# Hybrid delta-rule and sliding-window attention layer with mixture of experts

A Trainium2 kernel in raw Bass, and a series of changes to it. Each change is traced through the code, then its result is given.

The kernel runs one layer in a hand-synchronised program with a separate instruction stream per engine: SP loads inputs and weights, GpSimd builds constants and masks, and TensorE, VectorE and ScalarE share the arithmetic through eight PSUM banks. The attention part is unrolled in the order that ORDER lists, with semaphores marking each hand-over. The expert part is a runtime loop over n_blocks blocks of 64 token slots; the block count and the expert of each block after the first are read from the table nbl. SP streams each block's weights into slots of store, of which slots 0 to 3 exist twice, and the counters wgu_used, wdn_used and ld_slot hold loads and matmuls apart. A Tally counts the increments that one engine gives to a semaphore, and its step also makes that engine wait for its own increment.

## The inputs

The reference program's inputs, by name, type and shape:

~~~text
x: float32 [1, 256, 1024]
norm1_w: float32 [1, 1024]
w_in: float32 [1, 1024, 3592]
conv_w: float32 [1, 4, 1536]
a_log: float32 [1, 4]
dt_bias: float32 [1, 4]
gdn_norm_w: float32 [1, 128]
q_norm_w: float32 [1, 64]
k_norm_w: float32 [1, 64]
rel_bias: float32 [32, 8]
w_out: float32 [1, 1024, 1024]
norm2_w: float32 [1, 1024]
w_router: float32 [1, 1024, 32]
b_router: float32 [1, 32]
w_gate_up: float32 [1, 32, 1024, 2048]
b_gate_up: float32 [1, 32, 2048]
w_down: float32 [1, 32, 1024, 1024]
b_down: float32 [1, 32, 1024]
~~~

## The kernel

This version passes the check below. Parts that the changes do not touch are left out, as marked.

~~~python
import math
from contextlib import ExitStack
import concourse.bass as bass
import numpy as np
from concourse import mybir
ALU = mybir.AluOpType
ACT = mybir.ActivationFunctionType
AX_X = mybir.AxisListType.X
F32 = mybir.dt.float32
I32 = mybir.dt.int32
U32 = mybir.dt.uint32
P = 128
EPS = 1e-6
HG, DK = 4, 128
HS, DH = 8, 64
CONV_K = 4
BRANCHES = ((128, 1), (512, 4), (2048, 16))
REL_BUCKETS, REL_MAX_DIST = 32, 2048
N_EXP, TOP_K = 32, 4
LIMIT, ALPHA = 7.0, 1.702
SLOTS = 64
MASKED = -1e30
ABSENT = 1024.0
# ... lines 24 to 36 left out
RING = [1, 0, *range(2, 12), "f0", "f1", "f2", "f3"]
LATE_UNITS = {12: 4, 13: 7, 14: 4}
def attention_order():
    text = ("z7 01 11 z8 02 12 z9 03 13 z10 04 14 n0 z11 f0 f1 05 15 f2 f3 06 16 S0 z12 07 17 S1 08 y13 09 "
            "z13 0A T0 y14 0B O0 T1 0C O1 z14 1K S2 18 S3 T2 0M O2 19 T3 0N S4 0D O3 1A W0 T4 X0 S5 1B O4 W1 1C "
            "X1 1M T5 A0 O5 W2 1N W3 R0 1D L0 G0 X2 X3 A1 B0 C0 R1 L1 G1")
    names = {str(i): i for i in range(10)} | {"A": 10, "B": 11, "C": 12, "D": 13, "K": "K", "M": "M", "N": "N"}
    return [("gdn", int(w[0]), names[w[1]]) if w[0] in "01" else (w[0], int(w[1:]), None)
            for w in text.split()]
ORDER = attention_order()
PE_STAGES = {1, 2, 3, 4, 5, 6, 7, "K", 8, 9, 10, 11, 12, 13}
DVE_STAGES = PE_STAGES | {"M", "N"}
ACT_STAGES = {3, 4, 5, 7, 8, 9, "M", "N"}
# ... lines 50 to 53 left out
def stage_counts(stages):
    n, out = 0, {}
    for kind, t, s in ORDER:
        if kind == "gdn":
            n += s in stages
            out[t, s] = n
    return out
PE_DONE, DVE_DONE, ACT_DONE = (stage_counts(x) for x in (PE_STAGES, DVE_STAGES, ACT_STAGES))
GDN_SEQ = [(t, s) for kind, t, s in ORDER if kind == "gdn"]
def evacuated(user):
    return (RING + list(LATE_UNITS)).index(user) + 1
def z_bank(user):
    return LATE_UNITS[user] if user in LATE_UNITS else 5 + RING.index(user) % 3
class Tally:
    def __init__(self, eng, sem):
        self.eng, self.sem, self.n = eng, sem, 0
    def mark(self, ins):
        ins.then_inc(self.sem, 1)
        self.n += 1
    def step(self, ins):
        self.mark(ins)
        self.eng.wait_ge(self.sem, self.n)
def hybrid_layer(nc, x, norm1_w, w_in, conv_w, a_log, dt_bias, gdn_norm_w, q_norm_w, k_norm_w,
                 rel_bias, w_out, norm2_w, w_router, b_router, w_gate_up, b_gate_up, w_down,
                 b_down, dist_table, out):
    S, D = x.shape[1], x.shape[2]
    T = S // P
    KT = D // P
    C_GDN = 3 * HG * DK
    C_GATE, C_BA = C_GDN, C_GDN + HG * DK
    C_SWA = C_BA + 2 * HG
    MAXB = N_EXP + (S * TOP_K - N_EXP) // SLOTS + 1
    assert T == 2 and D == 1024 and w_in.shape[2] == C_SWA + 3 * HS * DH
    NB_MAX = MAXB - 1
    TW = S + P
    with ExitStack() as ctx:
        def sb(name, shape, dt=F32):
            return ctx.enter_context(nc.sbuf_tensor(name, shape, dt))
        def sem(name):
            return ctx.enter_context(nc.semaphore(name))
        SLOT = 2048
        ZPAD, ZSWA, MATS = 12 * (S + 4), 3 * T * 512, 6 * 512
        store = sb("store", [P, 4 * SLOT + ZPAD + ZSWA + MATS + 8 * SLOT])
        REST = 4 * SLOT + ZPAD + ZSWA + MATS
# ... lines 98 to 118 left out
        iota_e = sb("iota_e", [P, N_EXP])
        iota_b = sb("iota_b", [N_EXP, MAXB])
        col = sb("col", [P, 64])
        ba = sb("ba", [P, T, 2 * HG])
        gd = sb("gd", [P, 12, T, HG])
        wba = sb("wba", [P, KT, 2 * HG])
        brt = sb("brt", [P, N_EXP])
        own = sb("own", [N_EXP, MAXB])
        cw = sb("cw", [P, CONV_K, 12])
        nrm = sb("nrm", [P, 8, 32])
        rel = sb("rel", [REL_BUCKETS + 1, HS])
        parity = sb("parity", [1, MAXB], I32)
        nbl = sb("nbl", [1, 64], I32)
        xn, hn = arena1, arena1
        xnT, hnT = arena2, arena2
        mix_gdn, mix_swa = arena2[:, 0:HG], conv[:, 2 * HG:3 * HG]
        ug = arena1[:, 0, :].rearrange("p (t n) -> p t n", t=T)
        a1m = arena1[:].rearrange("p t d -> p (t d)").rearrange("p (m n) -> p m n", n=512)
        zpm = store[:, 4 * SLOT:4 * SLOT + 6 * 512].rearrange("p (m n) -> p m n", n=512)
        MAT = [dict(N=mats[:, 3 * t + 0], L=mats[:, 3 * t + 1], A=mats[:, 3 * t + 2],
                    D=zpm[:, 3 * t + 0], E=zpm[:, 3 * t + 1], F=zpm[:, 3 * t + 2],
                    G=a1m[:, 2 * t], H=a1m[:, 2 * t + 1], I=zswa[:, t], V=zswa[:, 2 + t])
# ... lines 141 to 152 left out
        SGT = qk[:, 1, 0:S]
        SEL = qk[:, 1, S:S + T * SLOTS].rearrange("p (t s) -> p t s", t=T)
        oh_cur = qk[0:N_EXP, 1, S + T * SLOTS:S + T * SLOTS + SLOTS]
        SG = qk[:, 2, 0:T * 2 * SLOTS].rearrange("p (t s) -> p t s", t=T)
        RM = qk[:, 2, 256:256 + T * MAXB].rearrange("p (t b) -> p t b", t=T)
        GB = qk[:, 2, 256 + T * MAXB:256 + 2 * T * MAXB].rearrange("p (t b) -> p t b", t=T)
# ... lines 159 to 168 left out
        gates = [qk[:, 2, 32 * t:32 * t + 32] for t in range(T)]
        oh, ohr, since = r3[0:N_EXP, 0:MAXB], r3[0:N_EXP, 64:64 + MAXB], r3[0:N_EXP, 128:128 + MAXB]
        rmT, gT = late[0:N_EXP, S:2 * S], late[0:N_EXP, 2 * S:3 * S]
        more, end, beg = (col[0:N_EXP, c:c + 1] for c in (24, 25, 26))
        bank = [ctx.enter_context(nc.psum_tensor(f"bank{i}", [P, 512], F32)) for i in range(8)]
        swa_s = [bank[5], bank[6]]
        fd_dram = nc.dram_tensor("bias_by_distance", [HS, P, TW], F32, kind="Internal").ap()
        ld_x, ld_nw, ld_ba, ld_small, ld_rel = (sem(n) for n in ("ld_x", "ld_nw", "ld_ba", "ld_small", "ld_rel"))
        ld_win = [sem(f"ld_win{i}") for i in range(4)]
        ld_wout, ld_nw2, ld_wr, ld_moe = sem("ld_wout"), sem("ld_nw2"), sem("ld_wr"), sem("ld_moe")
        ld_slot = [sem(f"ld_slot{i}") for i in range(12)]
        st_dist, ld_bias, st_out = sem("st_dist"), sem("ld_bias"), sem("st_out")
        consts, rel_one = sem("consts"), sem("rel_one")
        dve_step, act_step, pool_step = sem("dve_step"), sem("act_step"), sem("pool_step")
        x_sq, xn_ready, xT_psum, xnT_ready = sem("x_sq"), sem("xn_ready"), sem("xT_psum"), sem("xnT_ready")
# ... lines 184 to 199 left out
        cnt_psum, nb_ready, end_psum, rm_ready, rt_psum, rt_ready, tab_psum, tab_ready = (
            sem(n) for n in ("cnt_psum", "nb_ready", "end_psum", "rm_ready", "rt_psum", "rt_ready", "tab_psum",
                             "tab_ready"))
        wgu_used, wdn_used = sem("wgu_used"), sem("wdn_used")
        g_min, sig_ready, act_ready, actT_psum, actT_ready = (
            sem(n) for n in ("g_min", "sig_ready", "act_ready", "actT_psum", "actT_ready"))
# ... lines 206 to 211 left out
        PIECES = [512, 0, 1024, C_SWA, C_SWA + 512, C_SWA + 1024, C_GATE]
        CONV_AT = {1: 4, 2: 6, 3: 0, 4: 2, 5: 8, 6: 10}
        H_BANK = [0, 1, 5, 6]
        def slot_at(slot, odd=0):
            return slot * SLOT + odd * 4 * SLOT if slot < 4 else REST + (slot - 4) * SLOT
        def piece(j):
            at = slot_at(2 * (j % 4))
            return store[:, at:at + 2 * SLOT].rearrange("p (k n) -> p k n", n=512)
        def heads(ap, h=HG):
            return ap.rearrange("p (h n) -> p h n", h=h)
        def wide(cols, n):
            return cols.unsqueeze(2).to_broadcast([cols.shape[0], cols.shape[1], n])
        def each_head(mask):
            return mask.unsqueeze(1).to_broadcast([P, HG, P])
        def expert_tile(e_ap, slot):
            if slot < 8:
                src = w_gate_up[0][e_ap, slot * P:(slot + 1) * P, :]
                return src.rearrange("a p n -> p (a n)")
            s = slot - 8
            src = w_down[0][e_ap, 2 * s * P:2 * (s + 1) * P, :]
            return src.rearrange("a (j p) n -> p (a j) n", p=P)
        def slot_dst(slot, odd=0):
            dst = store[:, bass.ds(slot_at(slot, odd), SLOT)]
            return dst if slot < 8 else dst.rearrange("p (j n) -> p j n", n=D)
        @block.sync
        def _(sp):
            sp.dma_start(hx[:], x[0].rearrange("(t p) d -> p t d", p=P)).then_inc(ld_x, 16)
            sp.dma_start(nw[:], norm1_w.to_broadcast([P, D])).then_inc(ld_nw, 16)
            sp.dma_start(dtab, dist_table).then_inc(ld_rel, 16)
            sp.dma_start(cw_rows, conv_w[0].rearrange("i (c p) -> (i c) p", p=P)).then_inc(ld_rel, 16)
            for j, c0 in enumerate(PIECES):
                if j >= 4:
                    sp.wait_ge(z_psum, 2 * (j - 4) + 3)
                sp.dma_start(piece(j), win[:, :, c0:c0 + 512]).then_inc(ld_win[j % 4], 16)
                if j == 3:
                    sp.wait_ge(dist_ready, 1)
                    sp.dma_start(fd_dram, fdist.unsqueeze(1).to_broadcast([HS, P, TW])).then_inc(st_dist, 16)
                if j == 4:
                    sp.wait_ge(st_dist, 16)
                    sp.dma_start(bias[:], bass.AP(fd_dram.tensor, S - 1 - P, [[TW - 1, P], [P * TW, HS], [1, S]])
                                 ).then_inc(ld_bias, 16)
                    sp.dma_start(wout, w_out[0].rearrange("(k p) n -> p k n", p=P)).then_inc(ld_wout, 16)
            for s in (6, 7, 0, 1, 2, 3, 4, 5):
                j = 3 if s >= 6 else 4 + s // 2
                sp.wait_ge(z_psum, 2 * j + 3)
                sp.dma_start(slot_dst(s), expert_tile(slice(0, 1), s)).then_inc(ld_slot[s], 16)
            sp.wait_ge(xn_ready, T)
            sp.dma_start(nw[:], norm2_w.to_broadcast([P, D])).then_inc(ld_nw2, 16)
            sp.wait_ge(pt_psum, 5)
            sp.dma_start(wr, w_router[0].rearrange("(k p) e -> p k e", p=P)).then_inc(ld_wr, 16)
            sp.wait_ge(s_max, 6)
            sp.dma_start(bgu, b_gate_up[0]).then_inc(ld_moe, 16)
            sp.wait_ge(gdn_dve, DVE_DONE[1, "N"])
            sp.dma_start(bdn, b_down[0]).then_inc(ld_moe, 16)
            sp.wait_ge(h_psum, 2 * T)
            for s in range(8, 12):
                sp.dma_start(slot_dst(s), expert_tile(slice(0, 1), s)).then_inc(ld_slot[s], 16)
            for s in range(4):
                sp.dma_start(slot_dst(s, 1), expert_tile(slice(1, 2), s)).then_inc(ld_slot[s], 16)
            sp.wait_ge(tab_ready, 5)
            sp.wait_ge(consts, 18)
            n_blocks = sp.value_load(nbl[0:1, MAXB:MAXB + 1], min_val=N_EXP, max_val=NB_MAX)
            def load_rest(m, lag, e):
                for s in range(4, 12):
                    if s < 8:
                        sp.wait_ge(wgu_used, 8 * m + (s + 1 - 8 * lag))
                    else:
                        sp.wait_ge(wdn_used, 4 * m + (s - 7 - 4 * lag))
                    sp.dma_start(slot_dst(s), expert_tile(bass.ds(e, 1), s)).then_inc(ld_slot[s], 16)
            with sp.Fori(1, n_blocks - 1) as b:
                e = sp.value_load(nbl[0:1, bass.ds(b + 1, 1)], min_val=0, max_val=N_EXP - 1)
                odd = sp.value_load(parity[0:1, bass.ds(b + 1, 1)], min_val=0, max_val=1)
                loads = sp.snap(16 * b + 16)
                for s in range(4):
                    sp.wait_ge(wgu_used, 8 * b + (s - 7))
                    sp.wait_ge(ld_slot[s], loads)
                    sp.dma_start(slot_dst(s, odd), expert_tile(bass.ds(e, 1), s)).then_inc(ld_slot[s], 16)
                load_rest(b, 1, sp.value_load(nbl[0:1, bass.ds(b, 1)], min_val=0, max_val=N_EXP - 1))
            n_used = sp.value_load(nbl[0:1, MAXB + 1:MAXB + 2], min_val=N_EXP - 2, max_val=NB_MAX - 2)
            load_rest(n_used, 0, sp.value_load(nbl[0:1, bass.ds(n_used + 1, 1)], min_val=0, max_val=N_EXP - 1))
            for t in range(T):
                sp.wait_ge(out_ready, t + 1)
                sp.dma_start(out[0, t * P:(t + 1) * P, :], hx[:, t, :]).then_inc(st_out, 16)
            sp.wait_ge(st_out, 16 * T)
        @block.gpsimd
        def _(pool):
            c = Tally(pool, consts)
            c.mark(pool.memset(ones[:], 1.0))
            c.mark(pool.memset(ident[:], 0.0))
            c.mark(pool.memset(zpad, 0.0))
            c.mark(pool.iota(slot2[:], [[0, 2], [1, SLOTS]], base=0, channel_multiplier=0,
                             allow_small_or_imprecise_dtypes=True))
            c.mark(pool.iota(iota_e[:], [[1, N_EXP]], base=0, channel_multiplier=0,
                             allow_small_or_imprecise_dtypes=True))
            c.mark(pool.iota(iota_b[:], [[1, MAXB]], base=0, channel_multiplier=0,
                             allow_small_or_imprecise_dtypes=True))
            c.mark(pool.iota(col[:, 8:9], [[0, 1]], base=0, channel_multiplier=1,
                             allow_small_or_imprecise_dtypes=True))
            c.mark(pool.memset(m_out[:], -1.0))
            c.mark(pool.iota(parity[:].rearrange("p (h o) -> p h o", o=2), [[0, MAXB // 2], [1, 2]], base=0,
                             channel_multiplier=0))
            c.mark(pool.memset(col[:, 0:1], EPS))
            c.mark(pool.memset(col[:, 1:2], EPS * DK))
            c.step(pool.memset(col[:, 2:3], 1.0))
            c.mark(pool.affine_select(ident[:], ident[:], [[-1, P]], ALU.not_equal, 1.0, base=0,
                                      channel_multiplier=1))
            c.mark(pool.affine_select(ucum[:], ones[:], [[1, P]], ALU.is_ge, 0.0, base=0,
                                      channel_multiplier=-1))
            c.mark(pool.affine_select(ustr[:], ones[:], [[1, P]], ALU.is_gt, 0.0, base=0,
                                      channel_multiplier=-1))
            c.step(pool.affine_select(m_out[:], m_out[:], [[-1, P]], ALU.is_gt, 0.0, base=0,
                                      channel_multiplier=1))
            c.step(pool.affine_select(m_in[:].rearrange("p (b n) -> p b n", n=16),
                                      m_out[:].rearrange("p (b n) -> p b n", n=16),
                                      [[16, P // 16], [0, 16]], ALU.is_ge, 0.0, base=15,
                                      channel_multiplier=-1))
            c.step(pool.tensor_tensor(m_out[:], m_out[:], m_in[:], ALU.subtract))
            em, st = Tally(pool, emask_ready), Tally(pool, pool_step)
            for t in range(T):
                m = MAT[t]
                pool.wait_ge(e_ready, 2 * t + 2)
                pool.wait_ge(dec_act, 3)
                st.step(pool.tensor_tensor(heads(m["L"]), heads(m["N"]), wide(gd[:, 2, t], P), ALU.mult))
                st.step(pool.tensor_tensor(heads(m["N"]), heads(m["L"]), each_head(m_in[:]), ALU.mult))
                st.step(pool.tensor_tensor(heads(m["L"]), heads(m["L"]), each_head(m_out[:]), ALU.mult))
                em.mark(pool.tensor_tensor(heads(m["A"]), heads(m["A"]), each_head(ucum[:]), ALU.mult))
            l2, sq = Tally(pool, l2_sq), Tally(pool, swa_sq)
            for u in range(4):
                pool.wait_ge(silu_ready, u + 1)
                if u >= 2:
                    pool.wait_ge(l2_psum, u - 1)
                c0 = CONV_AT[u + 1]
                v = conv[:, c0:c0 + 2, :].rearrange("p c s -> p (c s)")
                l2.mark(pool.tensor_tensor(sc[:, u % 2], v, v, ALU.mult))
            for u in range(2 * T):
                pool.wait_ge(z_evac, evacuated(u + 7))
                if u < 2:
                    pool.wait_ge(l2_psum, u + 3)
                else:
                    pool.wait_ge(swa_ss, u - 1)
                sq.mark(pool.tensor_tensor(sc[:, u % 2], zswa[:, u], zswa[:, u], ALU.mult))
            pool.wait_ge(s_psum, 6)
            pool.memset(yb, 0.0).then_inc(zeroed, 1)
            pool.memset(SGT, 0.0).then_inc(zeroed, 1)
        @block.scalar
        def _(act):
# ... lines 358 to 362 left out
                     (col[0:DH, 17:18], q_norm_w.rearrange("a d -> d a")),
                     (col[DH:P, 17:18], q_norm_w.rearrange("a d -> d a")),
                     (col[0:DH, 18:19], k_norm_w.rearrange("a d -> d a")),
                     (col[DH:P, 18:19], k_norm_w.rearrange("a d -> d a")),
                     (brt[:], b_router.to_broadcast([P, N_EXP]))]
            for dst, src in small:
                act.dma_start(dst, src).then_inc(ld_small, 16)
            st = Tally(act, act_step)
            act.wait_ge(ld_x, 16)
            act.wait_ge(consts, 12)
            xs = Tally(act, x_sq)
            for t in range(T):
                st.step(act.activation(xn[:, t, :], hx[:, t, :], ACT.Square, accum_out=nrm[:, 0, t:t + 1]))
            xs.mark(act.activation(nrm[:, 1, 0:T], nrm[:, 0, 0:T], ACT.Sqrt, bias=col[:, 0:1], scale=1.0 / D))
            xt = Tally(act, xnT_ready)
            for i in range(2 * T):
                t, q = divmod(i, 2)
                act.wait_ge(xT_psum, i + 1)
                xt.mark(act.copy(xnT[:, 4 * q:4 * q + 4, t * P:(t + 1) * P], heads(bank[i][:])))
            z = Tally(act, z_evac)
            def evac(u):
                act.wait_ge(z_psum, {1: 1, 0: 2}.get(u, u + 1))
                src = bank[z_bank(u)]
                if u == 0:
                    z.mark(act.copy(ba[:], src[:, 0:T * 8].rearrange("p (t n) -> p t n", t=T)))
                elif u <= 6:
                    act.wait_ge(consts, 12)
                    z.mark(act.copy(zpad[:, CONV_AT[u]:CONV_AT[u] + 2, 3:3 + S],
                                    src[:].rearrange("p (c s) -> p c s", c=2)))
                elif u <= 12:
                    z.mark(act.copy(zswa[:, u - 7], src[:]))
                else:
                    z.mark(act.copy(gate[:, u - 13], src[:]))
            def flip(u):
                a, t = divmod(u, T)
                act.wait_ge(qkT_psum, u + 1)
                act.wait_ge(dec_dve, 2)
                z.mark(act.activation(qkT[:, a, :, t * P:(t + 1) * P],
                                      heads(bank[z_bank(f"f{u}")][:]), ACT.Copy,
                                      scale=col[:, 17 + a:18 + a]))
            si = Tally(act, silu_ready)
            def silu(u):
                act.wait_ge(conv_ready, u)
                v = conv[:, CONV_AT[u]:CONV_AT[u] + 2, :]
                si.mark(act.activation(v, v, ACT.Silu))
# ... lines 408 to 435 left out
            for u in range(4):
                act.wait_ge(l2_psum, u + 1)
                q = u >= 2
                st.mark(act.activation(a1m[:, u], bank[u][:], ACT.Ln, bias=col[:, 1:2] if q else col[:, 0:1],
                                       scale=float(DK) if q else 1.0))
            act.wait_ge(act_step, st.n)
            for u in range(4):
# ... lines 443 to 500 left out
                    act.wait_ge(gT_psum, a + 1)
                    Tally(act, gT_ready).mark(act.copy(gT[:, a * P:(a + 1) * P], bank[7][0:N_EXP, a * P:(a + 1) * P]))
            act.wait_ge(gT_psum, T)
            Tally(act, gT_ready).mark(act.copy(gT[:, P:2 * P], bank[7][0:N_EXP, P:2 * P]))
            act.wait_ge(xg_psum, 1)
            xr, yr, sr, gr2 = Tally(act, xg_ready), Tally(act, y_ready), Tally(act, sig_ready), Tally(act, SGT_ready)
            xr.mark(act.copy(xg, bank[6][:]))
            act.wait_ge(zeroed, 2)
            yr.mark(act.copy(yb[:, 0:1], yb[:, 0:1]))
            act.wait_ge(tab_ready, 5)
            n_blocks = act.value_load(nbl[0:1, MAXB:MAXB + 1], min_val=N_EXP, max_val=NB_MAX)
            with act.Fori(0, n_blocks) as b:
                act.wait_ge(g_min, b + 1)
                act.activation(sg, gt, ACT.Sigmoid, scale=ALPHA).then_inc(sig_ready, 1)
                act.wait_ge(SGT_psum, b + 1)
                act.copy(SGT, bank[7][:, 0:S]).then_inc(SGT_ready, 1)
                act.wait_ge(xg_psum, b + 2)
                act.copy(xg, bank[6][:]).then_inc(xg_ready, 1)
                act.wait_ge(wdn_used, 4 * b + 4)
                act.copy(yb, bank[7][:]).then_inc(y_ready, 1)
        @block.vector
        def _(dve):
# ... lines 523 to 526 left out
            st.step(dve.reciprocal(nrm[:, 1, 2:4], nrm[:, 1, 0:2]))
            xr = Tally(dve, xn_ready)
            for t in range(T):
                xr.mark(dve.scalar_tensor_tensor(out=xn[:, t, :], in0=hx[:, t, :], scalar=nrm[:, 1, 2 + t:3 + t],
                                                 in1=nw[:], op0=ALU.mult, op1=ALU.mult))
            dve.wait_ge(dist_psum, 1)
            Tally(dve, dist_ready).mark(dve.tensor_copy(fdist, bank[4][0:HS, 0:TW]))
            cwr = Tally(dve, cw_ready)
            cwr.step(dve.tensor_copy(cw[:].rearrange("p i c -> p (i c)"), bank[4][:, TW:TW + CONV_K * 12]))
            dve.wait_ge(consts, 18)
            st.mark(dve.tensor_scalar(own[:], iota_b[:], col[0:N_EXP, 8:9], None, ALU.is_equal))
            dd = Tally(dve, dec_dve)
            dve.wait_ge(z_evac, evacuated(0))
            dve.wait_ge(ld_small, 16 * 8)
            dd.step(dve.tensor_tensor(gd[:, 3], ba[:, :, HG:2 * HG],
                                      gd[:, 1, 0].unsqueeze(1).to_broadcast([P, T, HG]), ALU.add))
            dd.step(dve.tensor_scalar(col[:, 17:18], col[:, 17:18], DH ** -0.5, None, ALU.mult))
            st.step(dve.tensor_scalar(gd[:, 9], gd[:, 3], 0.0, None, ALU.max))
            dve.wait_ge(dec_act, 2)
            st.step(dve.tensor_tensor(gd[:, 9], gd[:, 9], gd[:, 4], ALU.add))
            gr = Tally(dve, g_ready)
            for t in range(T):
                gr.step(dve.scalar_tensor_tensor(out=gd[:, 9, t], in0=gd[:, 9, t], scalar=-1.0,
                                                 in1=gd[:, 0, 0], op0=ALU.mult, op1=ALU.mult))
            ur = Tally(dve, ug_ready)
            dve.wait_ge(xT_psum, 2 * T)
            dve.wait_ge(consts, 18)
            for t in range(T):
                for h in range(HG):
                    ur.mark(dve.tensor_scalar(ug[:, t, h * P:(h + 1) * P], ucum[:], gd[:, 9, t, h:h + 1], None,
                                              ALU.mult))
            gp = Tally(dve, gap_ready)
            dve.wait_ge(gc_psum, 1)
            st.step(dve.tensor_copy(gd[:, 5], bank[4][:, 0:8].rearrange("p (t h) -> p t h", t=T)))
            gp.mark(dve.tensor_tensor(gd[:, 6], bank[4][:, 8:16].rearrange("p (t h) -> p t h", t=T), gd[:, 5],
                                      ALU.subtract))
# ... lines 563 to 571 left out
            for u in range(1, 7):
                dve.wait_ge(z_evac, evacuated(u))
                pair = (CONV_AT[u], CONV_AT[u] + 1)
                for c in pair:
                    st.mark(dve.tensor_scalar(conv[:, c, :], zpad[:, c, 0:S], cw[:, 0, c:c + 1], None, ALU.mult))
                for i in range(1, CONV_K):
                    for c in pair:
                        dve.wait_ge(dve_step, st.n - 1)
                        ins = dve.scalar_tensor_tensor(out=conv[:, c, :], in0=zpad[:, c, i:i + S],
                                                       scalar=cw[:, i, c:c + 1], in1=conv[:, c, :],
                                                       op0=ALU.mult, op1=ALU.add)
                        if c == pair[1] and i == CONV_K - 1:
                            cr.mark(ins)
# ... lines 585 to 598 left out
            for kind, a, s in ORDER:
# ... lines 600 to 616 left out
                if kind == "A":
                    for hf in range(2):
                        dve.wait_ge(h_psum, 2 * a + hf + 1)
                        v = hx[:, a, hf * 512:(hf + 1) * 512]
                        hr.mark(dve.tensor_tensor(v, bank[H_BANK[2 * a + hf]][:], v, ALU.add))
                    continue
                if kind == "R":
# ... lines 624 to 650 left out
                if kind == "gdn":
                    t, m = a, MAT[a]
                    X, Y, Z = bank[2 * t], bank[2 * t + 1], bank[4]
# ... lines 654 to 706 left out
                    elif s == 13:
                        gdn.mark(dve.tensor_scalar(mix_gdn[:, :, t * P:(t + 1) * P], heads(X[:]), col[:, 16:17],
                                                   None, ALU.mult))
                    continue
                g = a
                n = 4 if g < 2 else 2
                if kind == "S":
# ... lines 714 to 717 left out
                    for r in range(2):
# ... lines 719 to 721 left out
                        else:
                            o_ = heads(sc[:, g % 2], 4)[:, r:4:2, :]
                            i_ = swa_s[r][:, 0:S].rearrange("p (h j) -> p h j", h=2)
                            b_ = bias[:, 4 * g + r:4 * g + 4:2, P:2 * P]
                        st.step(dve.tensor_tensor(o_, i_, b_, ALU.add))
                    c0 = 8 * (g % 2)
                    st.step(dve.reduce_max(nrm[:, 4, c0:c0 + n], heads(sc[:, g % 2], n), AX_X))
                    sm.mark(dve.tensor_scalar(nrm[:, 4, c0:c0 + n], nrm[:, 4, c0:c0 + n], -1.0, None, ALU.mult))
                elif kind == "T":
                    n_exp += n
# ... lines 732 to 745 left out
            cnt = bank[5][0:N_EXP, 0:1]
            st.step(dve.tensor_scalar(more, cnt, float(SLOTS), None, ALU.is_gt))
            for j in range(2, S // SLOTS):
                ins = dve.scalar_tensor_tensor(out=more, in0=cnt, scalar=float(j * SLOTS), in1=more,
                                               op0=ALU.is_gt, op1=ALU.add)
                (st.step if j < S // SLOTS - 1 else nb.mark)(ins)
            st.step(dve.scalar_tensor_tensor(out=rms, in0=bank[4][:, 0:T * N_EXP], scalar=ABSENT, in1=masks,
                                             op0=ALU.add, op1=ALU.mult))
            rmr = Tally(dve, rm_ready)
            rmr.step(dve.tensor_scalar(rms, rms, -ABSENT, None, ALU.add))
            for t in range(T):
                ins = dve.tensor_scalar(SEL[:, t, :], slot2[:, 0, :], rm[t][:, 0:1], None, ALU.is_equal)
            ins.then_inc(S_ready, 1)
            dve.tensor_copy(oh_cur, own[:, 0:1].to_broadcast([N_EXP, SLOTS])).then_inc(oh_ready, 1)
            dve.wait_ge(end_psum, 1)
            tr = Tally(dve, tab_ready)
            st.step(dve.tensor_scalar(col[0:N_EXP, 25:27], bank[5][0:N_EXP, 1:3], float(N_EXP), None, ALU.add))
            tr.mark(dve.tensor_scalar(nbl[0:1, MAXB:MAXB + 1], bank[5][0:1, 4:5], float(N_EXP), None, ALU.add))
            tr.mark(dve.tensor_scalar(nbl[0:1, MAXB + 1:MAXB + 2], bank[5][0:1, 4:5], float(N_EXP - 2), None,
                                      ALU.add))
            st.mark(dve.tensor_scalar(since, iota_b[:], beg, 1.0, ALU.subtract, ALU.add))
            st.step(dve.tensor_scalar(oh, iota_b[:], beg, None, ALU.is_ge))
            st.step(dve.scalar_tensor_tensor(out=oh, in0=iota_b[:], scalar=end, in1=oh, op0=ALU.is_lt,
                                             op1=ALU.mult))
            rt = Tally(dve, rt_ready)
            rt.step(dve.scalar_tensor_tensor(out=ohr, in0=since, scalar=-float(SLOTS), in1=oh, op0=ALU.mult,
                                             op1=ALU.mult))
            rt.mark(dve.tensor_tensor(oh, oh, own[:], ALU.add))
            dve.wait_ge(rt_psum, 1)
            rt.mark(dve.tensor_copy(rmT, bank[4][0:N_EXP, P:P + S]))
            dve.wait_ge(tab_psum, 1)
            tr.mark(dve.tensor_copy(nbl[0:1, 0:MAXB], bank[4][0:1, 0:MAXB]))
            tr.mark(dve.tensor_copy(RM, bank[7][:, 0:T * MAXB].rearrange("p (t b) -> p t b", t=T)))
            tr.step(dve.tensor_copy(GB, bank[7][:, 128:128 + T * MAXB].rearrange("p (t b) -> p t b", t=T)))
            dve.wait_ge(xgT_psum, 1)
            dve.tensor_copy(xgT, bank[6][:]).then_inc(xgT_ready, 1)
            n_blocks = dve.value_load(nbl[0:1, MAXB:MAXB + 1], min_val=N_EXP, max_val=NB_MAX)
            with dve.Fori(0, n_blocks) as b:
                dve.wait_ge(xg_psum, b + 1)
                for t in range(T):
                    ins = dve.tensor_scalar(SEL[:, t, :], slot2[:, 0, :], RM[:, t, bass.ds(b + 1, 1)], None,
                                            ALU.is_equal)
                ins.then_inc(S_ready, 1)
                for t in range(T):
                    ins = dve.tensor_scalar(SG[:, t, :], slot2[:].rearrange("p a s -> p (a s)"),
                                            RM[:, t, bass.ds(b, 1)], GB[:, t, bass.ds(b, 1)],
                                            ALU.is_equal, ALU.mult)
                ins.then_inc(SG_ready, 1)
                dve.wait_ge(wgu_used, 8 * b + 8)
                dve.tensor_scalar(gt, bank[4][:], LIMIT, None, ALU.min).then_inc(g_min, 1)
                dve.tensor_scalar(up, bank[5][:], LIMIT, -LIMIT, ALU.min, ALU.max).then_inc(dve_step, 1)
                dve.wait_ge(dve_step, 2 * b + (st.n + 1))
                dve.wait_ge(g_min, b + 1)
                dve.scalar_tensor_tensor(out=up, in0=up, scalar=1.0, in1=gt, op0=ALU.add,
                                         op1=ALU.mult).then_inc(dve_step, 1)
                dve.tensor_copy(oh_cur, oh[:, bass.ds(b + 1, 1)].to_broadcast([N_EXP, SLOTS])
                                ).then_inc(oh_ready, 1)
                dve.wait_ge(dve_step, 2 * b + (st.n + 2))
# ... lines 804 to 808 left out
                dve.tensor_copy(xgT, bank[6][:]).then_inc(xgT_ready, 1)
            dve.wait_ge(acc_done, n_blocks + 1)
            for t in range(T):
                for hf in range(2):
                    v = hx[:, t, hf * 512:(hf + 1) * 512]
                    ins = dve.tensor_tensor(v, bank[2 * t + hf][:], v, ALU.add)
                ins.then_inc(out_ready, 1)
        @block.tensor
        def _(pe):
            mm, tp = pe.matmul, pe.transpose
            pe.wait_ge(consts, 18)
            xt = Tally(pe, xT_psum)
            for i in range(2 * T):
                t, q = divmod(i, 2)
                pe.wait_ge(xn_ready, t + 1)
                for k in range(4):
                    ins = tp(bank[i][:, k * P:(k + 1) * P], xn[:, t, (4 * q + k) * P:(4 * q + k + 1) * P],
                             ident[:])
                xt.mark(ins)
            z = Tally(pe, z_psum)
            def ring_bank(user):
                i = RING.index(user)
                if i >= 3:
                    pe.wait_ge(z_evac, i - 2)
                return bank[z_bank(user)]
            def take_shared(step):
                for users, first in ((BANK4, None), (BANK7, ("z", "f2", None))):
                    if step not in users:
                        continue
                    i = users.index(step)
                    kind, a, s = (users[i - 1] if i else first) or ("", 0, None)
                    if kind == "z":
                        pe.wait_ge(z_evac, evacuated(a))
                    elif kind == "gdn":
                        pe.wait_ge(gdn_dve, DVE_DONE[a, s])
                    elif kind:
                        pe.wait_ge(pt_ready if kind == "T" else o_ready, a + 1)
            def unit(u, ks=range(KT)):
                if ks[0]:
                    dst = bank[z_bank(u)]
                elif u in LATE_UNITS:
                    take_shared(("z", u, None))
                    dst = bank[z_bank(u)]
                else:
# ... lines 853 to 896 left out
            def l2_sum(u):
                pe.wait_ge(gap_ready, 3)
                pe.wait_ge(l2_sq, u + 1)
                l2.mark(mm(bank[u][:], ones[:], sc[:, u % 2], start=True, stop=True))
# ... lines 901 to 914 left out
            def project(i, ks):
                t, hf = divmod(i, 2)
                for k in ks:
                    lhsT = mix_gdn[:, k] if k < HG else mix_swa[:, k - HG]
                    last = mm(bank[H_BANK[i]][:], lhsT[:, t * P:(t + 1) * P],
                              wout[:, k, hf * 512:(hf + 1) * 512], start=k == HG, stop=k == HG - 1)
                return last
            def open_mixture(t, halves):
                pe.wait_ge(ld_moe, 32)
                pe.wait_ge(gT_ready, t + 1)
                for hf in halves:
                    mm(bank[2 * t + hf][:], gT[:, t * P:(t + 1) * P], bdn[:, hf * 512:(hf + 1) * 512],
                       start=True, stop=False, skip_group_check=True)
            ht, lp = Tally(pe, hT_psum), Tally(pe, lg_psum)
            for kind, a, s in ORDER:
# ... lines 930 to 987 left out
                if kind == "gdn":
                    t, m = a, MAT[a]
                    X, Y, Z = bank[2 * t], bank[2 * t + 1], bank[4]
# ... lines 991 to 999 left out
                    def product(dst, lhsT, rhs, start=True, stop=True):
                        for h in range(HG):
                            c = slice(h * P, (h + 1) * P)
                            last = mm(dst[:, c], lhsT(h) if callable(lhsT) else lhsT[:, c],
                                      rhs(h) if callable(rhs) else rhs[:, c], start=start, stop=stop)
                        return last
                    def flip(dst, src):
                        for h in range(HG):
                            c = slice(h * P, (h + 1) * P)
                            last = tp(dst[:, c], src(h) if callable(src) else src[:, c], ident[:])
                        return last
# ... lines 1011 to 1100 left out
            def gather():
                for t in range(T):
                    for hf in range(2):
                        last = mm(bank[6][SLOTS * hf:SLOTS * (hf + 1), :], SEL[:, t, :],
                                  hn[:, t, hf * 512:(hf + 1) * 512], start=t == 0, stop=t == T - 1)
                last.then_inc(xg_psum, 1)
            def gather_flip():
                for c in range(4):
                    last = tp(bank[6][:, c * P:(c + 1) * P], xg[:, c * P:(c + 1) * P], ident[:])
                last.then_inc(xgT_psum, 1)
# ... lines 1111 to 1123 left out
            pe.wait_ge(gT_ready, T)
            mm(bank[4][0:1, 0:MAXB], col[0:N_EXP, 8:9], oh, start=True, stop=True)
            for t in range(T):
                c = slice(t * MAXB, (t + 1) * MAXB)
                mm(bank[7][:, c], rmT[:, t * P:(t + 1) * P], oh, start=True, stop=False)
                mm(bank[7][:, c], ones[0:N_EXP, :], ohr, start=False, stop=True)
                ins = mm(bank[7][:, 128 + t * MAXB:128 + (t + 1) * MAXB], gT[:, t * P:(t + 1) * P], oh,
                         start=True, stop=True)
            Tally(pe, tab_psum).mark(ins)
# ... lines 1133 to 1135 left out
            def combine():
                for t in range(T):
                    for hf in range(2):
                        last = mm(bank[2 * t + hf][:], SGT[SLOTS * hf:SLOTS * (hf + 1), t * P:(t + 1) * P],
                                  yb[SLOTS * hf:SLOTS * (hf + 1), :], start=False, stop=False,
                                  skip_group_check=True)
                last.then_inc(acc_done, 1)
            n_blocks = pe.value_load(nbl[0:1, MAXB:MAXB + 1], min_val=N_EXP, max_val=NB_MAX)
            def gate_up(b, odd):
                pe.wait_ge(xgT_ready, b + 1)
                pe.wait_ge(oh_ready, b + 1)
# ... lines 1147 to 1149 left out
                for k in range(KT):
                    pe.wait_ge(ld_slot[k], 16 * (b + 1))
                    c = (k % 4) * P + (k // 4) * SLOTS
                    for dst, hf, c0 in order:
                        last = mm(dst[SLOTS * hf:SLOTS * (hf + 1), :], xgT[:, c:c + SLOTS],
                                  store[:, slot_at(k, odd) + c0:slot_at(k, odd) + c0 + 512], start=False, stop=k == KT - 1)
                    last.then_inc(wgu_used, 1)
            def rest(b):
                pe.wait_ge(SG_ready, b + 1)
# ... lines 1159 to 1171 left out
                for f in range(KT):
                    if f % 2 == 0:
                        pe.wait_ge(ld_slot[8 + f // 2], 16 * (b + 1))
                    w = store[:, slot_at(8) + f * D:slot_at(8) + (f + 1) * D]
                    c = (f % 4) * P + (f // 4) * SLOTS
# ... lines 1177 to 1179 left out
                    if f % 2:
                        last.then_inc(wdn_used, 1)
            pe.wait_ge(zeroed, 2)
            def expert_block(b, odd):
                gate_up(b, odd)
                pe.wait_ge(y_ready, b + 1)
                combine()
                rest(b)
            with pe.Fori(0, n_blocks >> 1) as pair:
                expert_block(2 * pair, 0)
                expert_block(2 * pair + 1, 1)
            with pe.If(n_blocks & 1):
                expert_block(n_blocks - 1, 0)
            pe.wait_ge(y_ready, n_blocks + 1)
            combine()
_INS = ["x", "norm1_w", "w_in", "conv_w", "a_log", "dt_bias", "gdn_norm_w", "q_norm_w", "k_norm_w", "rel_bias",
        "w_out", "norm2_w", "w_router", "b_router", "w_gate_up", "b_gate_up", "w_down", "b_down"]
def kernel(**inputs):
    import numpy as _np
    import concourse.bacc as _bacc
    from concourse import mybir as _mybir
    from concourse.bass_utils import run_bass_kernel_spmd as _run
    nc = _bacc.Bacc("TRN2", target_bir_lowering=False, num_devices=1)
    arrays, args = {}, []
    for name in _INS + ["dist_table"]:
# ... lines 1205 to 1207 left out
        args.append(nc.dram_tensor(f"in_{name}_dram", a.shape, _mybir.dt.from_np(a.dtype), kind="ExternalInput").ap())
    shape = inputs["x"].shape
    args.append(nc.dram_tensor("out_dram", shape, _mybir.dt.float32, kind="ExternalOutput").ap())
# ... lines 1211 to 1214 left out
~~~

## The check

Each version is built for the chip and then run in the instruction-level simulator with its race detector on. The run must end, and the outputs must be finite and agree with the reference within bounds. A version can fail by a data race (a PSUM bank conflict among them), a semaphore race, a deadlock, NaN or inf, wrong values, a read of memory that it has not written, or a refusal by the build. The simulator fills memory that was never written with NaN and refuses most reads of bytes that still belong to an earlier tile.

## Change 1, to the kernel above

~~~diff
--- before.py
+++ after.py
@@ -127,7 +127,6 @@
         cw = sb("cw", [P, CONV_K, 12])
         nrm = sb("nrm", [P, 8, 32])
         rel = sb("rel", [REL_BUCKETS + 1, HS])
-        parity = sb("parity", [1, MAXB], I32)
         nbl = sb("nbl", [1, 64], I32)
         xn, hn = arena1, arena1
         xnT, hnT = arena2, arena2
@@ -268,27 +267,25 @@
                 sp.dma_start(slot_dst(s), expert_tile(slice(0, 1), s)).then_inc(ld_slot[s], 16)
             for s in range(4):
                 sp.dma_start(slot_dst(s, 1), expert_tile(slice(1, 2), s)).then_inc(ld_slot[s], 16)
-            sp.wait_ge(tab_ready, 5)
-            sp.wait_ge(consts, 18)
+            sp.wait_ge(tab_ready, 4)
             n_blocks = sp.value_load(nbl[0:1, MAXB:MAXB + 1], min_val=N_EXP, max_val=NB_MAX)
-            def load_rest(m, lag, e):
+            def load_rest(b, e):
                 for s in range(4, 12):
                     if s < 8:
-                        sp.wait_ge(wgu_used, 8 * m + (s + 1 - 8 * lag))
+                        sp.wait_ge(wgu_used, 8 * b + (s - 7))
                     else:
-                        sp.wait_ge(wdn_used, 4 * m + (s - 7 - 4 * lag))
+                        sp.wait_ge(wdn_used, 4 * b + (s - 11))
                     sp.dma_start(slot_dst(s), expert_tile(bass.ds(e, 1), s)).then_inc(ld_slot[s], 16)
             with sp.Fori(1, n_blocks - 1) as b:
+                load_rest(b, sp.value_load(nbl[0:1, bass.ds(b, 1)], min_val=0, max_val=N_EXP - 1))
                 e = sp.value_load(nbl[0:1, bass.ds(b + 1, 1)], min_val=0, max_val=N_EXP - 1)
-                odd = sp.value_load(parity[0:1, bass.ds(b + 1, 1)], min_val=0, max_val=1)
-                loads = sp.snap(16 * b + 16)
+                odd = (b + 1) & 1
                 for s in range(4):
                     sp.wait_ge(wgu_used, 8 * b + (s - 7))
-                    sp.wait_ge(ld_slot[s], loads)
+                    sp.wait_ge(ld_slot[s], 16 * b + 16)
                     sp.dma_start(slot_dst(s, odd), expert_tile(bass.ds(e, 1), s)).then_inc(ld_slot[s], 16)
-                load_rest(b, 1, sp.value_load(nbl[0:1, bass.ds(b, 1)], min_val=0, max_val=N_EXP - 1))
-            n_used = sp.value_load(nbl[0:1, MAXB + 1:MAXB + 2], min_val=N_EXP - 2, max_val=NB_MAX - 2)
-            load_rest(n_used, 0, sp.value_load(nbl[0:1, bass.ds(n_used + 1, 1)], min_val=0, max_val=N_EXP - 1))
+            load_rest(n_blocks - 1, sp.value_load(nbl[0:1, bass.ds(n_blocks - 1, 1)], min_val=0,
+                                                  max_val=N_EXP - 1))
             for t in range(T):
                 sp.wait_ge(out_ready, t + 1)
                 sp.dma_start(out[0, t * P:(t + 1) * P, :], hx[:, t, :]).then_inc(st_out, 16)
@@ -308,8 +305,6 @@
             c.mark(pool.iota(col[:, 8:9], [[0, 1]], base=0, channel_multiplier=1,
                              allow_small_or_imprecise_dtypes=True))
             c.mark(pool.memset(m_out[:], -1.0))
-            c.mark(pool.iota(parity[:].rearrange("p (h o) -> p h o", o=2), [[0, MAXB // 2], [1, 2]], base=0,
-                             channel_multiplier=0))
             c.mark(pool.memset(col[:, 0:1], EPS))
             c.mark(pool.memset(col[:, 1:2], EPS * DK))
             c.step(pool.memset(col[:, 2:3], 1.0))
@@ -369,7 +364,7 @@
                 act.dma_start(dst, src).then_inc(ld_small, 16)
             st = Tally(act, act_step)
             act.wait_ge(ld_x, 16)
-            act.wait_ge(consts, 12)
+            act.wait_ge(consts, 11)
             xs = Tally(act, x_sq)
             for t in range(T):
                 st.step(act.activation(xn[:, t, :], hx[:, t, :], ACT.Square, accum_out=nrm[:, 0, t:t + 1]))
@@ -386,7 +381,7 @@
                 if u == 0:
                     z.mark(act.copy(ba[:], src[:, 0:T * 8].rearrange("p (t n) -> p t n", t=T)))
                 elif u <= 6:
-                    act.wait_ge(consts, 12)
+                    act.wait_ge(consts, 11)
                     z.mark(act.copy(zpad[:, CONV_AT[u]:CONV_AT[u] + 2, 3:3 + S],
                                     src[:].rearrange("p (c s) -> p c s", c=2)))
                 elif u <= 12:
@@ -507,7 +502,7 @@
             xr.mark(act.copy(xg, bank[6][:]))
             act.wait_ge(zeroed, 2)
             yr.mark(act.copy(yb[:, 0:1], yb[:, 0:1]))
-            act.wait_ge(tab_ready, 5)
+            act.wait_ge(tab_ready, 4)
             n_blocks = act.value_load(nbl[0:1, MAXB:MAXB + 1], min_val=N_EXP, max_val=NB_MAX)
             with act.Fori(0, n_blocks) as b:
                 act.wait_ge(g_min, b + 1)
@@ -533,7 +528,7 @@
             Tally(dve, dist_ready).mark(dve.tensor_copy(fdist, bank[4][0:HS, 0:TW]))
             cwr = Tally(dve, cw_ready)
             cwr.step(dve.tensor_copy(cw[:].rearrange("p i c -> p (i c)"), bank[4][:, TW:TW + CONV_K * 12]))
-            dve.wait_ge(consts, 18)
+            dve.wait_ge(consts, 17)
             st.mark(dve.tensor_scalar(own[:], iota_b[:], col[0:N_EXP, 8:9], None, ALU.is_equal))
             dd = Tally(dve, dec_dve)
             dve.wait_ge(z_evac, evacuated(0))
@@ -550,7 +545,7 @@
                                                  in1=gd[:, 0, 0], op0=ALU.mult, op1=ALU.mult))
             ur = Tally(dve, ug_ready)
             dve.wait_ge(xT_psum, 2 * T)
-            dve.wait_ge(consts, 18)
+            dve.wait_ge(consts, 17)
             for t in range(T):
                 for h in range(HG):
                     ur.mark(dve.tensor_scalar(ug[:, t, h * P:(h + 1) * P], ucum[:], gd[:, 9, t, h:h + 1], None,
@@ -761,8 +756,6 @@
             tr = Tally(dve, tab_ready)
             st.step(dve.tensor_scalar(col[0:N_EXP, 25:27], bank[5][0:N_EXP, 1:3], float(N_EXP), None, ALU.add))
             tr.mark(dve.tensor_scalar(nbl[0:1, MAXB:MAXB + 1], bank[5][0:1, 4:5], float(N_EXP), None, ALU.add))
-            tr.mark(dve.tensor_scalar(nbl[0:1, MAXB + 1:MAXB + 2], bank[5][0:1, 4:5], float(N_EXP - 2), None,
-                                      ALU.add))
             st.mark(dve.tensor_scalar(since, iota_b[:], beg, 1.0, ALU.subtract, ALU.add))
             st.step(dve.tensor_scalar(oh, iota_b[:], beg, None, ALU.is_ge))
             st.step(dve.scalar_tensor_tensor(out=oh, in0=iota_b[:], scalar=end, in1=oh, op0=ALU.is_lt,
@@ -816,7 +809,7 @@
         @block.tensor
         def _(pe):
             mm, tp = pe.matmul, pe.transpose
-            pe.wait_ge(consts, 18)
+            pe.wait_ge(consts, 17)
             xt = Tally(pe, xT_psum)
             for i in range(2 * T):
                 t, q = divmod(i, 2)
@@ -1188,7 +1181,7 @@
             with pe.Fori(0, n_blocks >> 1) as pair:
                 expert_block(2 * pair, 0)
                 expert_block(2 * pair + 1, 1)
-            with pe.If(n_blocks & 1):
+            with pe.Fori(0, n_blocks & 1) as _:
                 expert_block(n_blocks - 1, 0)
             pe.wait_ge(y_ready, n_blocks + 1)
             combine()
~~~

The change deletes the parity table and the second block count, lowers the consts and tab_ready waits, computes odd arithmetically, moves load_rest first in SP's loop, and replaces pe.If with pe.Fori. Two things are to be checked: whether SP's loop fills the store half that expert_block reads, only after its previous use, and whether pe.Fori(0, n_blocks & 1) runs its body exactly when n_blocks is odd.

`expert_block(2 * pair, 0)` and `expert_block(2 * pair + 1, 1)` make block b read slots 0 to 3 from half b & 1. SP's `odd = (b + 1) & 1` puts slot s of block b + 1 over that of block b - 1. `sp.wait_ge(wgu_used, 8 * b + (s - 7))` asks for 8(b - 1) + s + 1, the increment on block b - 1's last matmul of slot s. The TensorE page of the Trainium skill says matmuls complete in program order, so the half is free. This place holds.

`min_val=N_EXP` gives every other printed `Fori` at least 16 trips. The new one has count 0 when n_blocks is an even N. A `Fori` tests its count at the backward branch behind the body, so the body still runs once.

The pairs have then covered blocks 0 to N - 1. VectorE makes N + 1 copies into `xgT`, one before its loop and N inside. The extra block's `pe.wait_ge(xgT_ready, b + 1)` asks for N, which copy N already gave. Its matmuls on slot 0 read `xgT[:, c:c + SLOTS]` unordered against the write of copy N + 1: a data race.

Verdict: it fails with a data race.

Result: the version failed with a data race.

~~~text
RaceCondition: Single-core race (core 0)
READ(conv) without proper synchronization with prior op WRITE(conv) which is DVE instruction #598, but this READ is only synchronized with DVE instructions through #597.
Prior Instruction I-1243 : DVE TensorCopy wait:S[xgT_psum]>=R[DVE_tmp_1240] out=[dt.float32@conv_set+512:[[3072, 128], [1, 512]]] in=[dt.float32@bank6_set:[[512, 128], [1, 512]]]  update:S[xgT_ready]++1
Current Instruction I-2245 :  PE Matmult wait:S[ld_slot0]>=R[PE_tmp_2242] out=[dt.float32@bank4_set:[[512, 64], [1, 512]]] in=[dt.float32@store_set:[[33840, 128], [1, 512]], dt.float32@conv_set+512:[[3072, 128], [1, 64]]] start_tensor_calc=False stop_tensor_calc=False tile_size=(128, 64) tile_position=(0, 0) 
~~~

## Change 2, to the kernel above

~~~diff
--- before.py
+++ after.py
@@ -507,7 +507,7 @@
             xr.mark(act.copy(xg, bank[6][:]))
             act.wait_ge(zeroed, 2)
             yr.mark(act.copy(yb[:, 0:1], yb[:, 0:1]))
-            act.wait_ge(tab_ready, 5)
+            act.wait_ge(tab_ready, 4)
             n_blocks = act.value_load(nbl[0:1, MAXB:MAXB + 1], min_val=N_EXP, max_val=NB_MAX)
             with act.Fori(0, n_blocks) as b:
                 act.wait_ge(g_min, b + 1)
~~~

The change lowers the ScalarE wait on tab_ready before its block loop from 5 to 4. Two things are to be checked: whether the write of nbl[0:1, MAXB:MAXB + 1] that act.value_load reads is complete once tab_ready reaches 4, and whether nothing ScalarE does after that wait depends on the fifth mark, the copy of bank[7] into GB.

`tr` marks tab_ready five times, in VectorE's order: `nbl[0:1, MAXB:MAXB + 1]`, `nbl[0:1, MAXB + 1:MAXB + 2]`, `nbl[0:1, 0:MAXB]`, `RM` and `GB`. `act.value_load` reads the entry that mark 1 writes. The ops on `since`, `oh`, `ohr` and `rmT` stand between marks 1 and 3, three of them steps at which VectorE waits for its own increment. Four of five marks must include mark 3 or a later one, so at a count of 4 the entry is written.

Mark 5 is a `tr.step`: VectorE itself waits for tab_ready to reach 5 before it enters its block loop. ScalarE's loop opens with `act.wait_ge(g_min, b + 1)`, and g_min is incremented by the op on `gt` inside VectorE's loop. The Sigmoid and the copies into `SGT`, `xg` and `yb`, with their reads of bank[7], therefore come after the `GB` copy. Between the lowered wait and g_min stands the `value_load`, which needs mark 1 alone.

Verdict: it passes the check.

Result: the version passed the check.

## Change 3, to the kernel above

~~~diff
--- before.py
+++ after.py
@@ -369,7 +369,7 @@
                 act.dma_start(dst, src).then_inc(ld_small, 16)
             st = Tally(act, act_step)
             act.wait_ge(ld_x, 16)
-            act.wait_ge(consts, 12)
+            act.wait_ge(consts, 11)
             xs = Tally(act, x_sq)
             for t in range(T):
                 st.step(act.activation(xn[:, t, :], hx[:, t, :], ACT.Square, accum_out=nrm[:, 0, t:t + 1]))
@@ -386,7 +386,7 @@
                 if u == 0:
                     z.mark(act.copy(ba[:], src[:, 0:T * 8].rearrange("p (t n) -> p t n", t=T)))
                 elif u <= 6:
-                    act.wait_ge(consts, 12)
+                    act.wait_ge(consts, 11)
                     z.mark(act.copy(zpad[:, CONV_AT[u]:CONV_AT[u] + 2, 3:3 + S],
                                     src[:].rearrange("p (c s) -> p c s", c=2)))
                 elif u <= 12:
~~~

The change lowers two ScalarE waits on consts, before the Square activations and before the zpad copies in evac, from 12 to 11. Two things are to be checked: whether the memsets of col[:, 0:1] and zpad are both complete once consts reaches 11, and whether every ScalarE read of col[:, 2:3], written by the twelfth mark, is ordered after it by some wait.

`c` counts GpSimd's constants: the zpad memset is mark 3, `col[:, 0:1]` is mark 10, `col[:, 1:2]` mark 11 and `col[:, 2:3]` mark 12. By the GPSIMD page of the Trainium skill, each core starts an instruction once it has finished its share of the one before, and an instruction completes when all eight cores have. Mark 12 therefore cannot complete ahead of mark 11, and a count of 11 stands for marks 1 to 11. Both memsets are in.

After the first lowered wait ScalarE issues two Square activations and one Sqrt with `bias=col[:, 0:1]`; none of them reads `col[:, 2:3]`. The next ScalarE line is `act.wait_ge(xT_psum, i + 1)`, which needs a transpose from TensorE. TensorE's stream opens with `pe.wait_ge(consts, 18)`, so xT_psum reaches 1 only when all eighteen marks are done.

Every ScalarE instruction behind that line, the zpad copies in `evac` among them, is thereby ordered after mark 12, whichever columns of `col` it reads.

Verdict: it passes the check.

Result: the version passed the check.

## Change 4, on top of change 2

~~~diff
--- before.py
+++ after.py
@@ -533,7 +533,7 @@
             Tally(dve, dist_ready).mark(dve.tensor_copy(fdist, bank[4][0:HS, 0:TW]))
             cwr = Tally(dve, cw_ready)
             cwr.step(dve.tensor_copy(cw[:].rearrange("p i c -> p (i c)"), bank[4][:, TW:TW + CONV_K * 12]))
-            dve.wait_ge(consts, 18)
+            dve.wait_ge(consts, 17)
             st.mark(dve.tensor_scalar(own[:], iota_b[:], col[0:N_EXP, 8:9], None, ALU.is_equal))
             dd = Tally(dve, dec_dve)
             dve.wait_ge(z_evac, evacuated(0))
~~~

The change lowers the VectorE wait on consts before the computation of own from 18 to 17. Two things are to be checked: whether iota_b and col[0:N_EXP, 8:9], which that instruction reads, are complete once consts reaches 17, and whether no VectorE instruction before the next consts wait touches m_out, which the eighteenth mark writes.

`own` is computed from `iota_b`, mark 6 on consts, and `col[0:N_EXP, 8:9]`, mark 7. Mark 12 is a `c.step`, so GpSimd issues marks 13 to 18 only after consts has reached 12. Marks 16 and 17 are steps too, and mark 18 is issued after mark 17 has counted. A count of 17 thus means exactly marks 1 to 17, and both operands are complete.

Mark 18 is `pool.tensor_tensor(m_out[:], m_out[:], m_in[:], ALU.subtract)`. From the lowered wait to VectorE's next `dve.wait_ge(consts, 18)` the code is printed without a gap. Its operands are `own`, `iota_b`, `ba`, columns 8 and 17 of `col`, and slices 0, 1, 3, 4 and 9 of `gd`.

Neither `m_out` nor `m_in` is among them, so the subtraction shares no byte with these instructions. What VectorE issues after the second wait, beginning with the products into `ug`, is still held until all eighteen marks are in.

Verdict: it passes the check.

Result: the version passed the check.

## Change 5, on top of change 4

~~~diff
--- before.py
+++ after.py
@@ -507,7 +507,7 @@
             xr.mark(act.copy(xg, bank[6][:]))
             act.wait_ge(zeroed, 2)
             yr.mark(act.copy(yb[:, 0:1], yb[:, 0:1]))
-            act.wait_ge(tab_ready, 4)
+            act.wait_ge(tab_ready, 5)
             n_blocks = act.value_load(nbl[0:1, MAXB:MAXB + 1], min_val=N_EXP, max_val=NB_MAX)
             with act.Fori(0, n_blocks) as b:
                 act.wait_ge(g_min, b + 1)
@@ -550,7 +550,7 @@
                                                  in1=gd[:, 0, 0], op0=ALU.mult, op1=ALU.mult))
             ur = Tally(dve, ug_ready)
             dve.wait_ge(xT_psum, 2 * T)
-            dve.wait_ge(consts, 18)
+            dve.wait_ge(consts, 17)
             for t in range(T):
                 for h in range(HG):
                     ur.mark(dve.tensor_scalar(ug[:, t, h * P:(h + 1) * P], ucum[:], gd[:, 9, t, h:h + 1], None,
~~~

The change restores the ScalarE wait on tab_ready to 5 and lowers the VectorE wait on consts before the ug products from 18 to 17. Two things are to be checked: whether every later VectorE access that needs the eighteenth mark's m_out is ordered after it by some wait, and whether ucum is complete once consts reaches 17.

`dve.wait_ge(xT_psum, 2 * T)` stands directly in front of the lowered wait. With T = 2 it asks for 4, the four `xt.mark(ins)` that TensorE gives to its transposes. TensorE's stream opens with `pe.wait_ge(consts, 18)`, ahead of the first transpose. When VectorE passes the xT_psum line, mark 18, the subtraction into `m_out`, has already counted. Everything later on VectorE is ordered behind it through TensorE, whatever it reads.

`ucum` is written by mark 14. Mark 16 is a `c.step`, so GpSimd issues mark 17 only after consts has reached 16. A count of 17 therefore includes mark 14, and the products into `ug` read a finished mask.

The ScalarE wait is raised to 5, and `tr` gives five marks. The fifth, the `GB` copy, follows the fourth, the `RM` copy, with no wait between them on VectorE. Reaching 5 needs nothing from another engine that reaching 4 did not, so the wait is met.

Verdict: it passes the check.

Result: the version passed the check.
